# A change to a kernel

A Trainium2 kernel in raw Bass. Each change is traced through the code before it is run; then its result is given, and at the end why.

## The inputs

From the reference program:

~~~python
D_MODEL = 1024
BATCH = 1
SEQ = 512
DEPTH = 2
N_MIXERS = 3
ROPE_THETA = 500000.0
NORM_EPS = 1e-6
BLOCK = 128
NEG_INF = -1e30
SWA_HEADS = 16
SWA_KV_HEADS = 4
SWA_HEAD_DIM = D_MODEL // SWA_HEADS
SWA_GROUP = SWA_HEADS // SWA_KV_HEADS
SWA_WINDOW = 128
SWA_ROT = SWA_HEAD_DIM // 4
RWKV_HEAD_DIM = 64
RWKV_HEADS = D_MODEL // RWKV_HEAD_DIM
RWKV_DECAY_LORA = 64
RWKV_A_LORA = 64
RWKV_GATE_LORA = 160
RWKV_GN_EPS = 64e-5
MLA_HEADS = 16
MLA_NOPE = 64
MLA_ROPE = 32
MLA_V = 64
MLA_Q_LORA = 384
MLA_KV_LORA = 256
FFN_DIM = 2816
CONV_WIDTH = 3
F32 = jnp.float32
DEPTH_2 = 1
N_MEM = 256
A_HEADS = 4
A_HEAD_DIM = 64
A_V_DIM = 2 * A_HEAD_DIM
B_GROUPS = ((128, 1), (512, 4), (2048, 16))
B_HEADS_PER_GROUP = 4
B_HEAD_DIM = 128
C_HEADS = 4
C_HEAD_DIM = 128
N_BRANCHES = 3
BRANCH_WIDTH = 512
D_FF = -(-8 * D_MODEL // (3 * 256)) * 256
Q_BLOCK = 128
EPS = 1e-6
ALIBI_MAX_BIAS = 8.0
A_QK_COLS = A_HEADS * 2 * A_HEAD_DIM
A_V_COLS = A_HEADS * A_V_DIM
D_IN = sum(IN_SIZES)
def setup_inputs(seed=0):
    out = dict(first_inputs(seed))
    for name, value in second_inputs(seed + 1).items():
        if name != "x":
            out[name + "_2"] = value
    return out
def setup_inputs(seed=0):
    import zlib
    import numpy as np
    out = dict(_drawn_inputs(seed))
    spreads = {}
    factors = {'swa_q_gain': 6.419,
     'swa_k_gain': 5.587,
     'swa_sinks': 8.0,
     'rwkv_w1': 4.434,
     'rwkv_w2': 4.402,
     'rwkv_lnx_b': 7.229,
     'norm_mix_2': 4.928,
     'b_gate_2': 8.0,
     'a_q_norm_2': 8.0,
     'a_k_norm_2': 8.0,
     'a_lambda_q2_2': 44.368,
     'a_lambda_k2_2': 200.0,
     'a_subln_2': 29.43,
     'b_q_norm_2': 8.0,
     'b_k_norm_2': 8.0,
     'mem_norm_2': 8.0,
     'c_q_norm_2': 8.0,
     'c_k_norm_2': 8.0,
     'norm_ffn_2': 5.373}
    for name, (base, spread) in spreads.items():
        noise = np.random.default_rng([zlib.crc32(name.encode()), seed]).standard_normal(out[name].shape)
        drawn = base * np.exp(spread * noise) if base else spread * noise
        out[name] = __import__('jax').numpy.asarray(drawn.astype(out[name].dtype))
    for name, factor in factors.items():
        out[name] = (out[name] * factor).astype(out[name].dtype)
    return out
~~~

## The kernel

This version passes the check below. Parts that the changes do not touch are left out, as marked.

~~~python
import math
from contextlib import ExitStack
import numpy as np
import concourse.bass as bass
from concourse import mybir
F32 = mybir.dt.float32
F32R = mybir.dt.float32r
ALU = mybir.AluOpType
ACT = mybir.ActivationFunctionType
AX = mybir.AxisListType
P = 128
T = 512
D = 1024
KT = D // P
TT = T // P
FFN = 2816
FT = FFN // P
N_MEM = 256
# ... lines 19 to 23 left out
C = 64
# ... lines 25 to 78 left out
    before, upto = [], []
# ... lines 80 to 83 left out
    after = [np.where(half_ == q, i > t, i < t) for q in range(2)]
# ... lines 85 to 103 left out
CONST_SIZE = [sum(CONST_W[n] for n in s) for s in CONST_SETS]
# ... lines 105 to 110 left out
    def inc(self, ins, name):
        assert self.names[self.n % len(self.names)] == name, (name, self.names[self.n % len(self.names)])
        ins.then_inc(self.sem, 1)
        self.n += 1
    def wait(self, eng, j, name):
        eng.wait_ge(self.sem, j * len(self.names) + self.index[name] + 1)
# ... lines 117 to 119 left out
def build(nc, ctx, x_in, mem_in, w_in, vec_in, row_in, const_in, small_in, x_spill, out):
# ... lines 121 to 134 left out
    def at(off, *dims):
        n = int(np.prod(dims))
        assert off + n <= TOTAL, off + n
        v = arena[:, off:off + n]
        if len(dims) == 1:
            return v
        if len(dims) == 2:
            return v.rearrange("p (a b) -> p a b", a=dims[0])
        return v.rearrange("p (a b c) -> p a b c", a=dims[0], b=dims[1])
# ... lines 144 to 166 left out
        off = 0
# ... lines 168 to 172 left out
    def kview(buf, which, name):
        o, w = const(which, name)
        return buf[:, o:o + w]
    ident, ones, blk = (kview(kc, 0, n) for n in ("ident", "ones", "blk"))
# ... lines 177 to 179 left out
    banks = ctx.enter_context(nc.psum_tensor("banks", [P, 8 * 512], F32))
# ... lines 181 to 192 left out
    off = 0
# ... lines 194 to 197 left out
        for _, n in cut(kts):
# ... lines 199 to 216 left out
    def split_high(act, w):
# ... lines 218 to 223 left out
        act.activation(wsplit[w % SPLITS][0][:, 0:n], ring[w % RING][:, 0:n], ACT.Copy).then_inc(w_high, 1)
# ... lines 225 to 236 left out
    def unit_list():
        out_ = []
        def add(ph, **k):
# ... lines 240 to 266 left out
    NBUF = 8
# ... lines 268 to 270 left out
    M = Mem()
    M.nsq = at(NORM, 2, 512)
    M.nacc, M.nrs = at(NORM + 1024, 512), at(NORM + 1536, 512)
    o = BASE + 2 * KT * T
    M.score = at(o, NBUF, 512); o += NBUF * 512
    M.pts = at(o, 2, 512); o += 1024
    M.sq = at(o, 2, 512); o += 1024
    M.rs = at(o, 2, 512); o += 1024
    M.stmp = at(o, 2, 512); o += 1024
    M.qn = at(o, 2, 512); o += 1024
    M.t1 = at(o, 2, 512); o += 1024
    M.q = at(o, KT, T); o += KT * T
    M.k = at(o, 4, T); o += 4 * T
    M.v = at(o, TT, 256); o += TT * 256
    M.o = at(o, TT, D); o += TT * D
    kp_swa = at(o, CONST_SIZE[1]); o += CONST_SIZE[1]
    assert o <= NORM, o
    F = Mem()
    o = BASE + 2 * KT * T
    F.hid = pair(o, FT, T); o += 2 * FT * T
    F.sg = at(o, 2, 512); o += 1024
    F.stmp = at(o, 2, 512); o += 1024
    assert o <= NORM, o
    F.acc = at(NORM, 4, 512)
# ... lines 295 to 379 left out
    OUT_BANK = {"swa_o": 2, "a_o": 5, "b_o": 2, "c_o": 2}
# ... lines 381 to 400 left out
    def act_split(act, name, i, src, dst):
# ... lines 402 to 404 left out
        act.activation(dst[0], src((s0 + i) % 2), ACT.Copy).then_inc(act_high, 1)
    def dve_split(dve, name, i, src, dst):
        s0 = SG[name][0]
        dve.wait_ge(act_high, s0 + i + 1)
        dve.tensor_tensor(dst[1], src((s0 + i) % 2), dst[0].bitcast(F32), ALU.subtract).then_inc(act_low, 1)
# ... lines 410 to 422 left out
    R = Mem()
    R.k = at(XAT, KT, T)
    R.h = at(o, KT, T); R.xx = at(o + KT * T, KT, T)
    o += 2 * KT * T
    R.r = at(o, KT, T); o += KT * T
    R.v = at(o, TT, D); o += TT * D
    R.w1h = at(o, T); o += T
    R.a1h = at(o, T); o += T
    R.g1h = at(o, 2, T); o += 2 * T
    R.xv = [pair(o, KT, T), pair(o + 2 * KT * T, KT, T)]
    o += 4 * KT * T
    R.stmp = at(o, 2, T); o += 2 * T
    R.vt = at(o, T); o += T
    assert o <= TOTAL, o
    o = BASE
    R.w2 = [at(o + 2 * P * i, 2, P) for i in range(2)]
    o += 4 * P
    kp_rw = at(o, CONST_SIZE[2]); o += CONST_SIZE[2]
# ... lines 441 to 443 left out
    o = BASE + 4 * KT * T + 4 * T
    CORE = o
    R.AR, R.BK = [], []
    for i in range(2):
        R.AR.append([at(o + 1024 * d, NC, 2, C) for d in range(2)]); o += 2048
# ... lines 449 to 457 stand in the diff
    R.X = at(o, 2, C); o += P
    R.SA = at(o, 2, C); o += P
    R.S = at(o, 2, C); o += P
    R.SF = at(o, 2, C); o += P
    R.bp, R.zt = at(o, T), at(o + T, T); o += 2 * T
    R.F = [at(o + 16 * i, 2, NC) for i in range(2)]; o += 32
    R.E, R.cc, R.dd = at(o, 2, NC), at(o + 16, 2, NC), at(o + 32, 2, NC); o += 48
    R.bon = [at(o + 8 * i, 8) for i in range(2)]; o += 16
    R.m8, R.v8 = at(o, 8), at(o + 8, 8); o += 16
    assert o <= TOTAL, o
    R.g2 = at(CORE, 2, D)
    R.z = pair(CORE + 2 * D, KT, T)
    R.ztmp = at(CORE + 2 * D + 2 * KT * T, 2, T)
# ... lines 471 to 475 left out
    VARIANTS = [("rw_v", 3), ("rw_w1", 1), ("rw_r", 0), ("rw_a1", 4), ("rw_k", 2), ("rw_g1", 5)]
    N_KP = 2
    PRE_PE = ["ss", "sw0", "sa0", "sw1", "sa1"]
    PRE_ACT = ["ksq", "rn", "sw0", "sa0", "sw1", "sa1", "er0", "ea0", "ei0", "er1", "ea1", "ei1", "F"]
    PRE_DVE = ["mx", "kkn", "G0", "G1", "AR0", "AR1"]
# ... lines 481 to 493 stand in the diff
                 ("bonus_pe", BON_PE), ("bonus_dve", BON_DVE),
                 ("post_pe", POST_PE), ("post_act", POST_ACT), ("post_dve", POST_DVE),
                 ("inv_pe", INV_PE), ("inv_act", INV_ACT), ("inv_dve", INV_DVE), ("inv_pool", INV_POOL),
# ... lines 497 to 503 stand in the diff
        ch = c if d == 0 else TT - 1 - c
        return d, ch, 2 * ch + p
    w2_full = [sem(f"w2_full{i}") for i in range(2)]
    xx_ready = sem("xx_ready")
    def pe_rwkv(pe, tile, turn_values):
        for i, (name, _) in enumerate(VARIANTS):
            for k, t in enumerate(tiles_of[name]):
                def turn_last():
                    if name == "rw_v" and k:
                        turn_values("rw_v", k - 1, R.vt)
                    elif i == 1:
# ... lines 515 to 518 left out
        rp, ra, rd, rg, bp, bd, op, oa, od, p2, a2, d2, g2, pc, ac, dc, gc = steps()
        def ss(j, bank):
            ra.wait(pe, j, "ksq")
            rp.inc(pe.matmul(bank, blk, rn, start=True, stop=True), "ss")
        def lora(j, n, bank):
            d = int(n[2])
            src, i = (R.w1h, 0) if n[:2] == "sw" else (R.a1h, 1)
            pe.wait_ge(w2_full[j % 2], 16 * (j // 2 + 1))
            rp.inc(pe.matmul(bank, R.w2[j % 2][hf(d), i, :], src[hf(d), :], start=True, stop=True), n)
        def bonus(j, bank):
            bd.wait(pe, j, "rkk")
            for t in range(TT):
                mm = pe.matmul(bank[:, 2 * t:2 * t + 2], bprod[:, t * P:(t + 1) * P], half, start=True, stop=True)
            bp.inc(mm, "sum")
        def turn_y(j, n, bank):
            od.wait(pe, j, "bp" if n == "bt" else "yn")
            for t in range(TT):
                src = R.bp[:, t * P:(t + 1) * P] if n == "bt" else R.Y[j % 2][0][:, t, :, :].rearrange("p a b -> p (a b)")
                mm = pe.transpose(bank[:, t * P:(t + 1) * P], src, ident)
            op.inc(mm, n)
        def aux(i, q):
            j, slot = i // TT, 2 * (i % TT) + q
            bank = PP[1]
            if slot == 0 and j + 1 < KT:
                ss(j + 1, bank)
            elif 1 <= slot <= 4 and j + 1 < KT:
                lora(j + 1, PRE_PE[slot], bank)
            elif slot == 5:
                bonus(j, bank)
            elif slot >= 6 and j:
                turn_y(j - 1, POST_PE[slot - 6], bank)
        def aux_left(i, q):
# ... lines 551 to 555 left out
            elif slot == 5:
                bd.wait(pe, j, "bon")
            elif slot == 6 and j:
                oa.wait(pe, j - 1, "zt")
            elif slot == 7 and j:
                od.wait(pe, j - 1, "z")
        def scores(i):
            j, c = i // TT, i % TT
            AR, BK = R.AR[j % 2], R.BK[j % 2]
            if c == 0:
# ... lines 566 to 581 stand in the diff
                        d, ch, n = lane(c, q, p)
                        for h in range(2):
# ... lines 584 to 659 stand in the diff
                                   start=True, stop=True)
            pc.inc(mm, "SA")
            for h in range(2):
# ... lines 663 to 680 stand in the diff
                                   start=False, stop=True)
                if last and h == 0:
                    pc.inc(mm, "S")
            pc.inc(mm, "Y")
        eye = kview(kp_rw, 2, "eye64")
        ss(0, psum[0])
        for b, n in enumerate(PRE_PE[1:]):
            lora(0, n, psum[1 + b])
        for i in range(ITERS + 1):
            off, seq = i < ITERS, i > 0
# ... lines 691 to 734 stand in the diff
        pe.wait_ge(kp_full, 16 * N_KP)
        for j in range(KT):
            if j >= 2:
                pe.wait_ge(z_ready, j - 1)
            pe.matmul(psum[2 + j % 2][:, :], R.g2[:, 0, j * P:(j + 1) * P], R.g1h[:, 0, :], start=True, stop=False)
            pe.matmul(psum[2 + j % 2][:, :], R.g2[0:32, 1, j * P:(j + 1) * P], R.g1h[0:32, 1, :], start=False, stop=True) \
              .then_inc(sem("g_done"), 1)
    def act_rwkv(act, link, copy_tiles):
# ... lines 743 to 752 left out
        for i, (name, _) in enumerate(VARIANTS):
# ... lines 754 to 764 left out
        rp, ra, rd, rg, bp, bd, op, oa, od, p2, a2, d2, g2, pc, ac, dc, gc = steps()
        def ksq(j):
            if j:
                rd.wait(act, j - 1, "AR1")
            ra.inc(act.activation(rn, R.k[:, j, :], ACT.Square, scale=vcol("k_k", j)), "ksq")
# ... lines 770 to 782 left out
        def factor(j, n):
            if n == "F":
                ra.inc(act.activation(R.F[j % 2], R.E, ACT.Exp, bias=ZB, scale=-KAPPA), n)
                return
            d = int(n[2])
            inc, exc = G[d], sw[d]
            s = -KAPPA if d == 0 else KAPPA
            rd.wait(act, j, f"G{d}")
            if n[:2] == "er":
                i = act.activation(er[d], inc if d == 0 else exc, ACT.Exp, bias=ZB, scale=s)
            elif n[:2] == "ea":
                i = act.activation(ea[d], exc if d == 0 else inc, ACT.Exp, bias=ZB, scale=s)
            else:
                i = act.activation(ei[d], inc if d == 0 else exc, ACT.Exp, bias=ZB, scale=-s)
            ra.inc(i, n)
# ... lines 798 to 801 left out
        def shifted_bonus(j, bank):
# ... lines 803 to 805 left out
            oa.inc(act.activation(R.zt, bank, ACT.Identity, bias=vcol("lnx_b", j)), "zt")
        ksq(0)
        act.preload_act_table_set("natural_log_exp_and_others")
        norm_k(0)
        for b, n in enumerate(PRE_PE[1:]):
            sigmoid(0, n, psum[1 + b])
        for n in PRE_ACT[6:]:
            factor(0, n)
        for i in range(ITERS + 1):
# ... lines 815 to 826 stand in the diff
                for p in range(2):
# ... lines 828 to 883 stand in the diff
                outputs(1)
        rstd(KT - 1)
        shifted_bonus(KT - 1, psum[2])
        barrier(act, "gate")
        for j in range(KT):
            act_split(act, "z", j, lambda p: R.ztmp[:, p, :], R.z[j])
    def pool_rwkv(pool, advance):
# ... lines 891 to 900 left out
        for name, _ in VARIANTS:
# ... lines 902 to 908 left out
        pool.dma_start(kp_rw, const_in[:, sum(CONST_SIZE[:2]):sum(CONST_SIZE[:3])]).then_inc(kp_full, 16)
        pool.wait_ge(kp_full, 16)
        barrier(pool, "core")
        rp, ra, rd, rg, bp, bd, op, oa, od, p2, a2, d2, g2, pc, ac, dc, gc = steps()
        eye = kview(kp_rw, 2, "eye64")
# ... lines 914 to 930 left out
        def keep_state(it, q):
            j, c, st = it // TT, it % TT, 2 * it + q
            if st:
                dc.wait(pool, st - 1, "S")
            else:
                rd.wait(pool, 0, "mx")
            if c == 0 and q == 0:
                ra.wait(pool, j, "F")
# ... lines 939 to 946 left out
        for i in range(ITERS + 1):
            off, seq = i < ITERS, i > 0
            j, c = i // TT, i % TT
            more = j + 1 < KT
            if seq:
                keep_state(i - 1, 0)
            if off:
# ... lines 954 to 963 stand in the diff
                    k_a(j + 1, 0)
                if c == 2 and more:
                    k_a(j + 1, 1)
                if c == 3 and more:
                    b_k(j + 1, 0)
            if seq:
                keep_state(i - 1, 1)
            if off and c == 3 and more:
                b_k(j + 1, 1)
        barrier(pool, "gate")
        pool.dma_start(R.g2, small_in[:, 2 * D:4 * D].rearrange("p (a b) -> p a b", a=2)).then_inc(kp_full, 16)
    def dve_rwkv(dve, link, move_values):
# ... lines 976 to 984 left out
        for i, (name, mu) in enumerate(VARIANTS):
            for kt in range(KT):
# ... lines 987 to 992 left out
                dve.scalar_tensor_tensor(R.stmp[:, (SG["xv"][0] + n_) % 2, :], R.xx[:, kt, :], vcol("mu", 8 * mu + kt), h[:, kt, :],
                                         ALU.mult, ALU.add).then_inc(xv_ready, 1)
# ... lines 995 to 1001 left out
        barrier(dve, "core")
        rp, ra, rd, rg, bp, bd, op, oa, od, p2, a2, d2, g2, pc, ac, dc, gc = steps()
        lanes = kview(kp_rw, 2, "lane_mask").rearrange("p (q b) -> p q b", q=2)
        diag = kview(kp_rw, 2, "diag").rearrange("p (q b) -> p q b", q=2)
# ... lines 1006 to 1011 stand in the diff
            rp.wait(dve, j, "ss")
            rd.inc(dve.tensor_scalar(rn, bank, 1e-24, None, ALU.max), "mx")
        def kk(j):
            ra.wait(dve, j, "rn")
# ... lines 1016 to 1018 left out
        def decay_sums(j, d):
            ra.wait(dve, j, f"sw{d}")
            rd.wait(dve, j, "kkn")
            if j:
                rg.wait(dve, j - 1, "BK1")
                ra.wait(dve, j - 1, "F")
# ... lines 1025 to 1054 left out
        def y_mean(j):
            ac.wait(dve, 2 * (TT * j + TT - 1) + 1, "Y")
# ... lines 1057 to 1086 left out
        def spread(i, slot):
            j, c = i // TT, i % TT
            more, prev = j + 1 < KT, j > 0
# ... lines 1090 to 1131 left out
            elif at_ == (3, "U3") and prev:
                y_normed(j - 1)
            elif at_ == (3, "U4") and more:
                a_(j + 1, 1)
            elif at_ == (3, "U5") and prev:
                y_out(j - 1, PP[1])
            elif at_ == (3, "U6") and more:
                r_(j + 1, 1)
        for i in range(ITERS + 1):
# ... lines 1141 to 1160 stand in the diff
                for d in range(2):
                    n = lane(c_, q, d ^ q)[2]
                    s_ = dve.scalar_tensor_tensor(R.S[:, d, :], PP[d][:, P:P + C], R.F[it // TT % 2][:, d, n:n + 1], R.SF[:, d, :],
                                                  ALU.mult, ALU.add)
# ... lines 1165 to 1201 stand in the diff
        y_average(KT - 1)
        y_centre(KT - 1)
        y_square(KT - 1)
        y_var(KT - 1)
        y_normed(KT - 1)
# ... lines 1207 to 1218 left out
    def _(sp):
# ... lines 1220 to 1233 left out
    def _(pe):
        def tile(t, rhs, gate=None, mid=None):
            wait_bank(pe, t)
            for p, (b0, n) in zip(pieces_of[t], cut(kts_of[t])):
                pe.wait_ge(w_low, p + 1)
                hi, lo = wsplit[p % SPLITS]
                for b in range(n):
# ... lines 1241 to 1248 left out
                    mm = pe.matmul(dst, lo[:, c], x[0], start=False, stop=kt == kts_of[t] - 1)
                    if b == n - 1:
                        mm.then_inc(piece_done, 1)
# ... lines 1252 to 1269 left out
        def turn_values(name, f, src):
# ... lines 1271 to 1277 left out
            for q in range(src.shape[-1] // P):
                mm = pe.transpose(psum[6 + v % 2][:, q * P:(q + 1) * P], src[:, q * P:(q + 1) * P], ident)
            mm.then_inc(v_turned, 1)
        def project(names, rhs, gate=None):
            seq = [(name, f, t, N_MEM if name in ("c_k", "c_v") else T) for name in names
                   for f, t in enumerate(tiles_of[name])]
            def small(i):
                if 1 <= i <= len(seq):
                    name, f, _, width = seq[i - 1]
# ... lines 1287 to 1301 left out
        def attend(ph):
            us = units[ph]
            L = LAG[ph]
            A = att(ph)
            def scores(U):
# ... lines 1307 to 1311 left out
                if ph == "swa":
                    a = 64 * (h % 2)
                    lhs, rhs = M.q[a:a + 64, h // 2, qs], M.k[a:a + 64, h // 4, ks]
                elif ph == "a":
                    lhs, rhs = B.aq[64 * c:64 * c + 64, h, qs], B.ak[64 * c:64 * c + 64, h, ks]
                elif ph == "c":
                    lhs, rhs = B.cq[:, h, qs], B.ck[:, h, ks]
                else:
                    lhs, rhs = B.bq[:, g, qs], B.bk[:, g, ks]
                pe.matmul(psum[2 + u % 3][:, 0:U["n"] * P], lhs, rhs, start=True, stop=True).then_inc(AT_S, 1)
            def turn(U):
# ... lines 1323 to 1326 left out
                for b in range(U["n"]):
                    mm = pe.transpose(psum[5 + u % 2][:, b * P:(b + 1) * P], A.score[:, u % NBUF, b * P:(b + 1) * P], ident)
                mm.then_inc(AT_PT, 1)
            def pv(U):
# ... lines 1331 to 1334 left out
                for b in range(U["n"]):
# ... lines 1336 to 1344 left out
                    mm = pe.matmul(psum[7][:, 0:v.shape[-1]], A.pts[:, u % 2, b * P:(b + 1) * P], v,
                                   start=U["first"] and b == 0, stop=U["last"] and b == U["n"] - 1)
                mm.then_inc(AT_V, 1)
            last = {"swa": "swa_k", "a": "a_k", "c": "c_q"}.get(ph, f"b_k{ph[-1]}")
            pe.wait_ge(HN_OUT if ph == "swa" else HN_Q, hn[last] + len(tiles_of[last]))
# ... lines 1350 to 1359 left out
        def turn_out(name, src, n, after=None):
            for f in range(n):
# ... lines 1362 to 1366 left out
                for q in range(TT):
                    mm = pe.transpose(psum[OUT_BANK[name] + f % 2][:, q * P:(q + 1) * P], src(f, q), ident)
                mm.then_inc(turned, 1)
# ... lines 1370 to 1373 left out
        def ffn(L):
            name = ("ch0", "ch1", "ffn")[L]
            fm(f"up{L}", h_split, gate=lambda kt: wait_split(pe, name, kt))
            fm(f"down{L}", lambda kt: F.hid[kt], gate=lambda kt: wait_split(pe, f"hid{L}", kt))
# ... lines 1378 to 1425 left out
    def _(act):
# ... lines 1427 to 1430 left out
        def hn_tiles(name, n, group, width=T, src=None):
            h0 = hn[name]
            s = att(name)
            for i in range(n):
                H = h0 + i
                if src is None:
                    t = tiles_of[name][i]
                    wait_tile(act, t)
                    bank = bank_of(t)
                else:
                    bank = src(i)
                if H >= 2:
                    act.wait_ge(HN_ST, H - 1)
                act.activation(s.sq[:, H % 2, 0:width], bank[:, 0:width], ACT.Square).then_inc(HN_SQ, 1)
# ... lines 1445 to 1452 left out
        def copy_tiles(name, dst, func=ACT.Copy, only=None, buffers=2):
# ... lines 1454 to 1464 left out
        def square(name, j, src, width=T):
            n = NORMS.index(name)
            i = KT * n + j
            if n and name != "mem":
                act.wait_ge(x_ready, NXB[name] + j + 1)
            if i >= 2:
                act.wait_ge(N_ACC, i - 1)
            act.activation(M.nsq[:, i % 2, 0:width], src[:, j, :], ACT.Square).then_inc(N_SQ, 1)
# ... lines 1473 to 1492 left out
        def attend(ph):
            us = units[ph]
            L = LAG[ph]
# ... lines 1496 to 1529 left out
        def ffn(L):
            if L < 2:
                for n, t in enumerate(tiles_of[f"up{L}"]):
# ... lines 1533 to 1542 left out
                    if g:
# ... lines 1544 to 1547 left out
                        act.activation(F.sg[:, m % 2, :], F.acc[:, (44 * L + 2 * i) % 4, :], ACT.Silu).then_inc(sem("silu"), 1)
                        if i:
                            act_split(act, f"hid{L}", i - 1, lambda p: F.stmp[:, p, :], F.hid[i - 1])
            else:
                for n, t in enumerate(tiles_of["up2"]):
                    i = n // 2
                    advance(t)
                    if n % 2 == 0:
# ... lines 1556 to 1558 left out
                        act.activation(F.sg[:, i % 2, :], bank_of(t)[:, :], ACT.Silu).then_inc(glu_gate, 1)
# ... lines 1560 to 1593 left out
        def values(name, width=T):
            h = {"b_v1": "b0", "b_v2": "b1", "b_v3": "b2", "c_v": "b3"}.get(name)
            if h:
                act.wait_ge(AT_V, units[h][-1]["u"] + 1)
            copy_tiles(name, lambda k: (B.pts[:, (VT[name][0] + k) % 2, 0:width], P))
# ... lines 1599 to 1651 left out
    def _(pool):
        link = linker(pool, pool_chain)
        def add_square(name, j, width=T):
# ... lines 1655 to 1663 left out
            else:
                pool.wait_ge(N_ACC, i)
                pool.tensor_tensor(a, a, s, ALU.add).then_inc(N_ACC, 1)
# ... lines 1667 to 1727 left out
    def _(dve):
        link = linker(dve, dve_chain)
        def norm(name, src=xT, dst=None, tmp=None, width=T):
# ... lines 1731 to 1743 left out
        def hn_tiles(name, n, gain, dst, rope=False, width=T, src=None, after=None):
            h0 = hn[name]
            s = att(name)
            def rotate(i):
# ... lines 1748 to 1754 left out
                dve.tensor_tensor(d, d, tw, ALU.add).then_inc(HN_OUT, 1)
# ... lines 1756 to 1772 left out
        def move_values(name, dst, only=None):
# ... lines 1774 to 1783 left out
        def add_x(name):
            for k, t in enumerate(tiles_of[name]):
                wait_tile(dve, t)
                dve.tensor_tensor(xT[:, k, :], bank_of(t)[:, :], xT[:, k, :], ALU.add).then_inc(x_ready, 1)
        def attend(ph):
            us = units[ph]
            L = LAG[ph]
# ... lines 1791 to 1793 left out
            for s in range(len(us) + L + 2):
                r = s - L - 2
                if 0 <= r < len(us) and us[r]["last"]:
# ... lines 1797 to 1805 left out
                    elif ph == "a":
# ... lines 1807 to 1809 left out
                        else:
                            link(dve.tensor_tensor(ri, ri, lam, ALU.mult))
                            dve.wait_ge(AT_D, U["G"])
                            dve.scalar_tensor_tensor(B.O4[:, qb, h * P:(h + 1) * P], psum[7][:, 0:P], ri, B.tA,
                                                     ALU.mult, ALU.add).then_inc(AT_D, 1)
# ... lines 1815 to 1822 left out
                if s < len(us):
# ... lines 1824 to 1828 left out
                    if ph == "c":
                        dve.tensor_reduce(mx, bank, AX.X, ALU.max).then_inc(AT_M, 1)
                    else:
# ... lines 1832 to 1839 left out
                        dve.tensor_tensor_reduce(out=A.score[:, u % NBUF, 0:w], in0=bank, in1=bias, scale=1.0,
                                                 scalar=3 * NEG, op0=ALU.add, op1=ALU.max, accum_out=mx).then_inc(AT_M, 1)
                    if U["last"]:
# ... lines 1843 to 1848 left out
                        else:
                            a = (u - 2) % 12
                            dve.tensor_reduce(nm, mxc[:, a:a + 3], AX.X, ALU.max, negate=True).then_inc(AT_N, 1)
        def ffn(L):
# ... lines 1853 to 1855 left out
            for i in range(FT):
                tmp = F.stmp[:, (SG[f"hid{L}"][0] + i) % 2, :]
                dve_free(dve, f"hid{L}", i)
                if L < 2:
                    for g in range(2):
# ... lines 1861 to 1865 left out
                        dve.scalar_tensor_tensor(a[:, 0:T - 1], b[:, 1:T], vcol("conv_w", L * 132 + 88 + g * FT + i),
                                                 a[:, 0:T - 1], ALU.mult, ALU.add).then_inc(conv_done, 1)
# ... lines 1868 to 2018 left out
    col = lambda v: np.asarray(v).reshape(-1, P).T
    two = lambda v: np.concatenate([v, v])[:, None]
# ... lines 2021 to 2055 left out
~~~

## The check

Each version is built for the chip and then run in the instruction-level simulator with its race detector on. The run must end, and the outputs must be finite and agree with the reference within bounds. A version can fail by a data race, a semaphore race, a deadlock, NaN or inf, wrong values, a read of memory that it has not written, or a refusal by the build. The simulator fills memory that was never written with NaN and refuses most reads of bytes that still belong to an earlier tile. The race detector takes semaphore waits and drains, with what follows from them, as order. Queue order serves between TensorE's matmuls and transposes, except in the row-tile case below; on another engine it does not order a compute instruction's write after an earlier compute instruction's read, whatever the distance. It also counts as data races, when nothing orders them, two engines on one PSUM bank and 32-partition quadrant, reads included; two matmuls from different row tiles of one tiling mode into one bank and quadrant; and two Pool instructions in which different Q7 cores both read or both write the same 16 partitions, the cores being counted from each operand's start partition. A wait on an engine's compute instruction covers its earlier compute instructions. Most reads of SBUF or PSUM bytes last written under another tensor's name are refused, padding included.

## Change 1, to the kernel above

~~~diff
--- before.py
+++ after.py
@@ -449,9 +449,11 @@
         R.BK.append([[at(o + 1024 * d + 512 * i_, T) for i_ in range(2)] for d in range(2)]); o += 2048
     R.Y = [[at(o + 1024 * i + 512 * d, TT, 2, C) for d in range(2)] for i in range(2)]; o += 2048
     R.AM = [at(o + 768 * i, 2, 2, 3 * C) for i in range(2)]; o += 2 * 768
-    R.TK = [at(o + 768 * i, 2, 384) for i in range(2)]; o += 2 * 768
+    R.TK = [at(o + 512 * i, 2, 256) for i in range(2)]; o += 1024
     R.U = [at(o + 256 * i, 2, 2, C) for i in range(2)]; o += 512
     R.D = at(o, 2, 2, C); o += 256
+    R.DF = at(o, 2, C); o += P
+    R.E2, R.E4 = at(o, 2, C), at(o + P, 2, C); o += 2 * P
     R.NM = at(o, 2, 3, P); o += 768
     R.P2 = at(o, 2, 2, P); o += 512
     R.P4 = at(o, 2, 2, P); o += 512
@@ -481,13 +483,11 @@
     PRE_POOL = ["kd0", "kd1", "BK0", "BK1", "kds"]
     BON_PE, BON_DVE = ["sum"], ["rkk", "bon"]
     POST_PE, POST_ACT, POST_DVE = ["bt", "yt"], ["rstd", "zt"], ["bp", "ysum", "var", "yn", "z"]
-    two = lambda *s: [f"{n}_{h}" for n in s for h in range(2)]
-    INV_PE = ["NT", "A"] + two("S1") + ["S2_0", "U2_0", "S2_1", "U2_1", "S3_0", "U3_0", "S3_1", "U3_1"] + \
-        two("T", "U4", "Q1", "U5", "Q2", "U6")
-    INV_ACT = two("S1", "S2", "S3", "T", "Q1", "Q2")
-    INV_DVE = two("DT", "D", "M", "U2", "U3", "U4", "U5", "U6")
-    INV_POOL = two("U1")
-    SEQ_PE, SEQ_ACT, SEQ_DVE, SEQ_POOL = ["R", "SA", "S", "Y"], ["SA", "Y"], ["X", "S"], ["SF"]
+    INV_PE = ["NT", "A", "S1", "S2", "U2", "S3", "U3", "T", "U4", "Q1", "U5", "Q2", "U6"]
+    INV_ACT = ["S1", "S2", "U2", "S3", "U3", "T", "U4", "Q1", "Q2"]
+    INV_DVE = ["NM", "DF", "D", "M", "S1", "S2", "U2", "S3", "U3", "U4", "Q1", "U5", "Q2", "U6"]
+    INV_POOL = ["U1", "E2", "E4"]
+    SEQ_PE, SEQ_ACT, SEQ_DVE, SEQ_POOL = ["V", "R", "SA", "S", "Y"], ["X", "SA", "Y"], ["S"], ["SF"]
     def steps():
         return [Steps(sem("core_" + n), l) for n, l in
                 (("pre_pe", PRE_PE), ("pre_act", PRE_ACT), ("pre_dve", PRE_DVE), ("pre_pool", PRE_POOL),
@@ -497,7 +497,7 @@
                  ("seq_pe", SEQ_PE), ("seq_act", SEQ_ACT), ("seq_dve", SEQ_DVE), ("seq_pool", SEQ_POOL))]
     ITERS = KT * TT
     PI, PJ, PX, PP = psum[0:2], psum[2:4], psum[4:6], psum[6:8]
-    both_x = banks[:, 4 * 512:6 * 512].rearrange("p (h b) -> p h b", h=2)
+    both_i, both_j, both_x = (banks[:, 1024 * k:1024 * k + 1024].rearrange("p (h b) -> p h b", h=2) for k in range(3))
     hf = lambda i: slice(64 * i, 64 * i + 64)
     def lane(c, q, p):
         d = p ^ q
@@ -566,16 +566,25 @@
                 rd.wait(pe, j, "AR1")
                 rg.wait(pe, j, "BK1")
             if i:
-                a2.wait(pe, i - 1, "Q2_1")
+                a2.wait(pe, i - 1, "Q2")
+                d2.wait(pe, i - 1, "Q2")
             for q in range(2):
                 for p in range(2):
                     d, ch, n = lane(c, q, p)
                     for h in range(2):
                         mm = pe.matmul(PJ[h][hf(p), C * q:C * q + C], AR[d][hf(h), n, 0, :], BK[d][0][hf(h), C * n:C * n + C],
                                        start=True, stop=True)
+            for q in range(2):
+                for p in range(2):
+                    d, ch, n = lane(c, q, p)
+                    mm = pe.matmul(PJ[1][hf(1 - p), P + C * (1 - q):P + C * (2 - q)], BK[d][0][hf(1), C * n:C * n + C],
+                                   AR[d][hf(1), n, 0, :], start=True, stop=True)
             p2.inc(mm, "NT")
+        def lane_scores(i):
+            j, c = i // TT, i % TT
+            AR, BK = R.AR[j % 2], R.BK[j % 2]
             if i:
-                d2.wait(pe, i - 1, "U6_1")
+                d2.wait(pe, i - 1, "U6")
             for k in range(2):
                 for q in range(2):
                     for p in range(2):
@@ -584,76 +593,99 @@
                             mm = pe.matmul(PI[h][hf(p), 256 * q + P * k:256 * q + P * k + P], BK[d][k][hf(h), C * n:C * n + C],
                                            AR[d][hf(h), n, :, :].rearrange("p a b -> p (a b)"), start=True, stop=True)
             p2.inc(mm, "A")
-        def product(bank, col, lhs, rhs):
+        def product(into, col, lhs, rhs):
             for q in range(2):
+                for r in range(2):
+                    for h in range(2):
+                        mm = pe.matmul(into[h][hf(r ^ h), col + C * q:col + C * q + C], lhs(hf(r), h, q), rhs(hf(r), h, q),
+                                       start=True, stop=True)
+            return mm
+        def half_of(buf, k):
+            return lambda r, h, q: buf[r, h, k, C * q:C * q + C]
+        def square(i, s):
+            if s == 1:
+                d2.wait(pe, i, "D")
+                m, mt = (lambda r, h, q: R.D[r, h, q, :]), half_of(R.NM, 0)
+            else:
+                a2.wait(pe, i, f"S{s - 1}")
+                d2.wait(pe, i, f"S{s - 1}")
+                src = R.P2 if s == 2 else R.P4
+                m, mt = half_of(src, 0), half_of(src, 1)
+            if s < 3:
+                product(PJ, 0, mt, m)
+                mm = product(PJ, P, m, mt)
+            else:
+                mm = product(PJ, 0, m, mt)
+            p2.inc(mm, f"S{s}")
+        def grow(i, s):
+            u = lambda r, h, q: R.U[i % 2][r, h, q, :]
+            if s == 2:
+                d2.wait(pe, i, "M")
+                g2.wait(pe, i, "U1")
+                g2.wait(pe, i, "E2")
+                lhs = lambda r, h, q: R.E2[r, q, :] if h else R.P2[r, 0, 1, C * q:C * q + C]
+            elif s == 3:
+                d2.wait(pe, i, "U2")
+                a2.wait(pe, i, "U2")
+                g2.wait(pe, i, "E4")
+                lhs = lambda r, h, q: R.E4[r, q, :] if h else R.P4[r, 0, 1, C * q:C * q + C]
+            elif s == 4:
+                a2.wait(pe, i, "S3")
+                d2.wait(pe, i, "S3")
+                a2.wait(pe, i, "U3")
+                d2.wait(pe, i, "U3")
+                lhs = lambda r, h, q: R.D[r, h, q, :]
+            else:
+                a2.wait(pe, i, f"Q{s - 4}")
+                d2.wait(pe, i, f"Q{s - 4}")
+                lhs, u = half_of(R.P2, 1), half_of(R.P2, 0)
+            p2.inc(product(PI, 0, lhs, u), f"U{s}")
+        def merge(i, m):
+            u = lambda r, h, q: R.U[i % 2][r, h, q, :]
+            if m == 1:
+                a2.wait(pe, i, "T")
+                a2.wait(pe, i, "U4")
+                d2.wait(pe, i, "U4")
+            else:
+                d2.wait(pe, i, "U5")
+            product(PJ, 0, half_of(R.NM, m), u)
+            p2.inc(product(PJ, P, u, lambda r, h, q: eye[r, :]), f"Q{m}")
+        def tokens(i):
+            j, c = i // TT, i % TT
+            a2.wait(pe, i, "S3")
+            d2.wait(pe, i, "S3")
+            for d in range(2):
+                ch = lane(c, 0, d)[1]
+                for k in range(2):
+                    mm = pe.transpose(PJ[d][:, P * k:P * k + P], R.BK[j % 2][d][k][:, ch * P:(ch + 1) * P], ident)
+            p2.inc(mm, "T")
+        def read_values(it, q):
+            c, st = it % TT, 2 * it + q
+            if st:
+                ac.wait(pe, st - 1, "Y")
+            for h in range(2):
                 for p in range(2):
-                    mm = pe.matmul(bank[hf(p), col + C * q:col + C * q + C], lhs(hf(p), q), rhs(hf(p), q), start=True, stop=True)
-            return mm
-        def half_of(buf, h, k):
-            return lambda r, q: buf[r, h, k, C * q:C * q + C]
-        def square(i, h, s):
-            if s == 1:
-                d2.wait(pe, i, f"D_{h}")
-                m, mt = (lambda r, q: R.D[r, h, q, :]), half_of(R.NM, h, 0)
-            else:
-                a2.wait(pe, i, f"S{s - 1}_{h}")
-                src = R.P2 if s == 2 else R.P4
-                m, mt = half_of(src, h, 0), half_of(src, h, 1)
-            if s < 3:
-                product(PJ[h], 0, mt, m)
-                mm = product(PJ[h], P, m, mt)
-            else:
-                mm = product(PJ[h], 0, m, mt)
-            p2.inc(mm, f"S{s}_{h}")
-        def grow(i, h, s):
-            u = lambda r, q: R.U[i % 2][r, h, q, :]
-            if s == 2:
-                d2.wait(pe, i, f"M_{h}")
-                g2.wait(pe, i, f"U1_{h}")
-                lhs = half_of(R.P2, h, 1)
-            elif s == 3:
-                d2.wait(pe, i, f"U2_{h}")
-                lhs = half_of(R.P4, h, 1)
-            elif s == 4:
-                d2.wait(pe, i, f"U3_{h}")
-                lhs = lambda r, q: R.D[r, h, q, :]
-            else:
-                a2.wait(pe, i, f"Q{s - 4}_{h}")
-                lhs, u = half_of(R.P2, h, 1), half_of(R.P2, h, 0)
-            p2.inc(product(PI[h], 0, lhs, u), f"U{s}_{h}")
-        def merge(i, h, m):
-            u = lambda r, q: R.U[i % 2][r, h, q, :]
-            if m == 1:
-                a2.wait(pe, i, f"T_{h}")
-            d2.wait(pe, i, f"U{m + 3}_{h}")
-            product(PJ[h], 0, half_of(R.NM, h, m), u)
-            p2.inc(product(PJ[h], P, u, lambda r, q: eye[r, :]), f"Q{m}_{h}")
-        def tokens(i, h):
-            j, c = i // TT, i % TT
-            a2.wait(pe, i, f"S3_{h}")
-            ch = lane(c, 0, h)[1]
-            for k in range(2):
-                pe.transpose(PJ[h][:, P * k:P * k + P], R.BK[j % 2][h][k][:, ch * P:(ch + 1) * P], ident)
-            v = lambda r, q: R.v[r, lane(c, q, r.start // 64)[1], j * P + C * h:j * P + C * h + C]
-            p2.inc(product(PJ[h], 2 * P, lambda r, q: R.AM[i % 2][r, h, q, C:2 * C], v), f"T_{h}")
+                    mm = pe.matmul(PX[h][hf(p), 0:C], R.AM[it % 2][hf(p), h, q, C:2 * C], values(it, c, q, p, h),
+                                   start=True, stop=False)
+            pc.inc(mm, "V")
         def read_state(it, q):
             j, c, st = it // TT, it % TT, 2 * it + q
             if st:
                 dc.wait(pe, st - 1, "S")
-                ac.wait(pe, st - 1, "Y")
+            pc.wait(pe, st, "V")
             for k in range(2):
                 for p in range(2):
                     d, ch, n = lane(c, q, p)
                     for h in range(2):
                         mm = pe.matmul(PX[h][hf(p), C * k:C * k + C], R.AR[j % 2][d][hf(h), n, k, :], R.S[hf(h), d, :],
-                                       start=True, stop=k == 0)
+                                       start=k == 1, stop=k == 0)
             pc.inc(mm, "R")
         def values(it, c, q, p, h):
             return R.v[hf(p), lane(c, q, p)[1], it // TT * P + C * h:it // TT * P + C * h + C]
         def solve(it, q):
             c, st = it % TT, 2 * it + q
-            d2.wait(pe, it, "U6_1")
-            dc.wait(pe, st, "X")
+            d2.wait(pe, it, "U6")
+            ac.wait(pe, st, "X")
             for h in range(2):
                 for p in range(2):
                     mm = pe.matmul(PP[0][hf(p), C * h:C * h + C], R.U[it % 2][hf(p), h, q, :], R.X[hf(p), h, :],
@@ -663,18 +695,20 @@
                 for p in range(2):
                     pe.matmul(PX[h][hf(p), C:2 * C], R.AM[it % 2][hf(p), h, q, 2 * C:3 * C], values(it, c, q, p, h),
                               start=False, stop=False)
-        def advance_state(it, q):
+        def push_state(it, q):
             c, st = it % TT, 2 * it + q
             ac.wait(pe, st, "SA")
-            last = c == TT - 1 and q == 1
-            for k in (() if last else (1, 0)):
+            if c == TT - 1 and q == 1:
+                return
+            for k in (1, 0):
                 for h in range(2):
                     for d in range(2):
                         g = d ^ q
                         mm = pe.matmul(PP[d][hf(h), P:P + C], R.TK[it % 2][hf(g), d, P * k + C * h:P * k + C * h + C],
                                        values(it, c, q, g, h) if k else R.SA[hf(g), h, :], start=k == 1, stop=k == 0)
-            if not last:
-                pc.inc(mm, "S")
+            pc.inc(mm, "S")
+        def outputs(it, q):
+            last = it % TT == TT - 1 and q == 1
             for h in range(2):
                 for p in range(2):
                     mm = pe.matmul(PX[h][hf(p), C:2 * C], R.AM[it % 2][hf(p), h, q, 0:C], R.SA[hf(p), h, :],
@@ -691,44 +725,51 @@
             if off:
                 scores(i)
             if seq:
+                read_values(i - 1, 0)
+            if off:
+                lane_scores(i)
+            if seq:
                 read_state(i - 1, 0)
             if off:
-                aux(i, 0)
-                square(i, 0, 1)
-                square(i, 1, 1)
+                square(i, 1)
             if seq:
                 solve(i - 1, 0)
             if off:
-                for s in (2, 3):
-                    for h in range(2):
-                        square(i, h, s)
-                        grow(i, h, s)
+                aux(i, 0)
+                square(i, 2)
+                grow(i, 2)
                 aux_left(i, 0)
             if seq:
-                advance_state(i - 1, 0)
+                push_state(i - 1, 0)
             if off:
-                tokens(i, 0)
-                tokens(i, 1)
-                grow(i, 0, 4)
-                grow(i, 1, 4)
+                square(i, 3)
+                grow(i, 3)
+            if seq:
+                outputs(i - 1, 0)
+            if off:
+                tokens(i)
+            if seq:
+                read_values(i - 1, 1)
+            if off:
+                grow(i, 4)
             if seq:
                 read_state(i - 1, 1)
             if off:
                 aux(i, 1)
-                for h in range(2):
-                    merge(i, h, 1)
-                for h in range(2):
-                    grow(i, h, 5)
+                merge(i, 1)
             if seq:
                 solve(i - 1, 1)
             if off:
-                for h in range(2):
-                    merge(i, h, 2)
-                for h in range(2):
-                    grow(i, h, 6)
+                grow(i, 5)
                 aux_left(i, 1)
             if seq:
-                advance_state(i - 1, 1)
+                push_state(i - 1, 1)
+            if off:
+                merge(i, 2)
+            if seq:
+                outputs(i - 1, 1)
+            if off:
+                grow(i, 6)
         turn_y(KT - 1, "bt", psum[2])
         turn_y(KT - 1, "yt", psum[3])
         barrier(pe, "gate")
@@ -815,12 +856,16 @@
             off, seq = i < ITERS, i > 0
             j, c = i // TT, i % TT
             more = j + 1 < KT
-            def ev(name, h, dst, n):
-                p2.wait(act, i, f"{name}_{h}")
-                a2.inc(act.activation(dst, PJ[h][:, 0:n], ACT.Copy), f"{name}_{h}")
+            flat = lambda v: v.rearrange("p a b -> p (a b)")
+            def ev(name, src, dst):
+                p2.wait(act, i, name)
+                a2.inc(act.activation(dst, src, ACT.Copy), name)
+            def rhs(q):
+                pc.wait(act, 2 * (i - 1) + q, "R")
+                ac.inc(act.activation(R.X, both_x[:, :, 0:C], ACT.Copy), "X")
             def solved(q):
                 pc.wait(act, 2 * (i - 1) + q, "SA")
-                ac.inc(act.activation(R.SA.rearrange("p a b -> p (a b)"), PP[0][:, 0:P], ACT.Copy), "SA")
+                ac.inc(act.activation(flat(R.SA), PP[0][:, 0:P], ACT.Copy), "SA")
             def outputs(q):
                 it = i - 1
                 pc.wait(act, 2 * it + q, "Y")
@@ -828,56 +873,58 @@
                     d, ch, n = lane(it % TT, q, p)
                     o_ = act.activation(R.Y[it // TT % 2][d][hf(p), ch, :, :], both_x[hf(p), :, C:2 * C], ACT.Copy)
                 ac.inc(o_, "Y")
-            flat = lambda v: v.rearrange("p a b -> p (a b)")
+            if off and c == 0 and more:
+                ksq(j + 1)
+            if seq:
+                rhs(0)
             if off:
-                if c == 0 and more:
-                    ksq(j + 1)
-                for h in range(2):
-                    ev("S1", h, flat(R.P2[:, h, :, :]), 256)
+                ev("S1", PJ[0][:, 0:256], flat(R.P2[:, 0, :, :]))
+            if seq:
+                solved(0)
+            if off:
                 if c == 1 and more:
                     sigmoid(j + 1, "sa0", PP[1])
                 if c == 2 and more:
                     sigmoid(j + 1, "sa1", PP[1])
                 if c == 3 and j:
                     shifted_bonus(j - 1, PP[1])
-            if seq:
-                solved(0)
-            if off:
-                for h in range(2):
-                    ev("S2", h, flat(R.P4[:, h, :, :]), 256)
+                ev("S2", PJ[0][:, 0:256], flat(R.P4[:, 0, :, :]))
+                ev("U2", PI[1][:, 0:P], flat(R.U[i % 2][:, 1, :, :]))
                 if c == 3 and more:
                     factor(j + 1, "er1")
-                for h in range(2):
-                    ev("S3", h, flat(R.D[:, h, :, :]), P)
+                ev("S3", PJ[0][:, 0:P], flat(R.D[:, 0, :, :]))
+                ev("U3", PI[1][:, 0:P], flat(R.U[i % 2][:, 1, :, :]))
                 if c == 0 and more:
                     norm_k(j + 1)
                 if c == 2 and more:
                     factor(j + 1, "er0")
+            if seq:
+                outputs(0)
+            if off:
+                ev("T", both_j[:, :, 0:256], R.TK[i % 2])
+                ev("U4", PI[1][:, 0:P], flat(R.U[i % 2][:, 1, :, :]))
+                if c == 2 and more:
+                    factor(j + 1, "ea0")
                 if c == 3 and more:
                     factor(j + 1, "ea1")
             if seq:
-                outputs(0)
+                rhs(1)
             if off:
-                for h in range(2):
-                    ev("T", h, R.TK[i % 2][:, h, :], 384)
-                if c == 2 and more:
-                    factor(j + 1, "ea0")
                 if c == 3 and more:
                     factor(j + 1, "ei1")
-                    factor(j + 1, "F")
-                for h in range(2):
-                    ev("Q1", h, flat(R.P2[:, h, :, :]), 256)
                 if c == 0 and more:
                     sigmoid(j + 1, "sw0", PP[1])
                 if c == 1 and more:
                     sigmoid(j + 1, "sw1", PP[1])
+                ev("Q1", PJ[0][:, 0:256], flat(R.P2[:, 0, :, :]))
             if seq:
                 solved(1)
             if off:
                 if c == 2 and more:
                     factor(j + 1, "ei0")
-                for h in range(2):
-                    ev("Q2", h, flat(R.P2[:, h, :, :]), 256)
+                if c == 3 and more:
+                    factor(j + 1, "F")
+                ev("Q2", PJ[0][:, 0:256], flat(R.P2[:, 0, :, :]))
                 if c == 2 and j:
                     rstd(j - 1)
             if seq:
@@ -954,10 +1001,15 @@
                 if c == 0 and j + 2 < KT:
                     rp.wait(pool, j, "sa1")
                     load_w2(j + 2)
-                for h in range(2):
-                    d2.wait(pool, i, f"D_{h}")
-                    g2.inc(pool.tensor_tensor(R.U[i % 2][:, h, :, :], R.D[:, h, :, :],
-                                              eye.unsqueeze(1).to_broadcast([P, 2, C]), ALU.add), f"U1_{h}")
+                d2.wait(pool, i, "D")
+                pool.tensor_tensor(R.U[i % 2][:, 0, :, :], R.D[:, 0, :, :], eye.unsqueeze(1).to_broadcast([P, 2, C]), ALU.add)
+                for q in range(2):
+                    u_ = pool.tensor_tensor(R.U[i % 2][:, 1, q, :], R.DF[:, 1 - q, :], eye, ALU.add)
+                g2.inc(u_, "U1")
+                for s, src, dst in ((1, R.P2, R.E2), (2, R.P4, R.E4)):
+                    d2.wait(pool, i, f"S{s}")
+                    g2.inc(pool.tensor_tensor(dst, src[:, 1, 1, :].rearrange("p (q b) -> p q b", q=2),
+                                              eye.unsqueeze(1).to_broadcast([P, 2, C]), ALU.add), f"E{2 * s}")
                 if c == 0:
                     k_sum(j)
                 if c == 1 and more:
@@ -1006,6 +1058,7 @@
         below = const(2, "diag_t")[0]
         below = kp_rw[:, below:below + 3 * P].rearrange("p (m b) -> p m b", m=3)
         reset = kview(kp_rw, 2, "reset")
+        eye = kview(kp_rw, 2, "eye64")
         c8 = lambda v: v.rearrange("p (c t) -> p c t", c=NC)
         flat = lambda v: v.rearrange("p a b -> p (a b)")
         def floor_k(j, bank):
@@ -1141,20 +1194,22 @@
             off, seq = i < ITERS, i > 0
             j, c = i // TT, i % TT
             more = j + 1 < KT
+            us = R.U[i % 2].rearrange("p h q b -> p h (q b)")
             def add_u(s):
-                for h in range(2):
-                    p2.wait(dve, i, f"U{s}_{h}")
-                    u = flat(R.U[i % 2][:, h, :, :])
-                    d2.inc(dve.tensor_tensor(u, PI[h][:, 0:P], u, ALU.add), f"U{s}_{h}")
-            def add_values(q):
-                it = i - 1
-                pc.wait(dve, 2 * it + q, "R")
-                dc.inc(dve.tensor_tensor(R.X, both_x[:, :, 0:C], R.TK[it % 2][:, :, 2 * P + C * q:2 * P + C * q + C], ALU.add), "X")
+                p2.wait(dve, i, f"U{s}")
+                d2.inc(dve.tensor_tensor(us[:, 0, :], PI[0][:, 0:P], us[:, 0, :], ALU.add), f"U{s}")
+            def add_both(s):
+                p2.wait(dve, i, f"U{s}")
+                d2.inc(dve.tensor_tensor(us, both_i[:, :, 0:P], us, ALU.add), f"U{s}")
+            def ev(name, dst):
+                p2.wait(dve, i, name)
+                d2.inc(dve.tensor_copy(dst, PJ[1][:, 0:256]), name)
             def new_state(q):
                 it = i - 1
                 st, c_ = 2 * it + q, it % TT
                 gc.wait(dve, st, "SF")
                 if c_ == TT - 1 and q == 1:
+                    pc.wait(dve, st, "R")
                     dc.inc(dve.memset(R.S, 0.0), "S")
                     return
                 pc.wait(dve, st, "S")
@@ -1165,37 +1220,37 @@
                 dc.inc(s_, "S")
             if off:
                 p2.wait(dve, i, "NT")
-                for h in range(2):
-                    d2.inc(dve.tensor_tensor(R.NM[:, h, :, :], PJ[h][:, 0:P].unsqueeze(1).to_broadcast([P, 3, P]), below, ALU.mult),
-                           f"DT_{h}")
+                d2.inc(dve.tensor_tensor(R.NM, both_j[:, :, 0:P].unsqueeze(2).to_broadcast([P, 2, 3, P]),
+                                         below.unsqueeze(1).to_broadcast([P, 2, 3, P]), ALU.mult), "NM")
+                d2.inc(dve.tensor_tensor(flat(R.DF), PJ[1][:, P:2 * P], flat(diag), ALU.mult), "DF")
                 p2.wait(dve, i, "A")
-                four = [PI[h].rearrange("p (q b) -> p q b", q=2) for h in range(2)]
-                for h in range(2):
-                    d2.inc(dve.tensor_tensor(R.D[:, h, :, :], four[h][:, :, 0:C], diag, ALU.mult), f"D_{h}")
-            if seq:
-                add_values(0)
-            if off:
-                for h in range(2):
-                    d2.inc(dve.tensor_tensor(R.AM[i % 2][:, h, :, :], four[h][:, :, C:4 * C], lanes, ALU.mult), f"M_{h}")
+                four = banks[:, 0:1024].rearrange("p (h q b) -> p h q b", h=2, q=2)
+                d2.inc(dve.tensor_tensor(R.D, four[:, :, :, 0:C], diag.unsqueeze(1).to_broadcast([P, 2, 2, C]), ALU.mult), "D")
+                d2.inc(dve.tensor_tensor(R.AM[i % 2], four[:, :, :, C:4 * C],
+                                         lanes.unsqueeze(1).to_broadcast([P, 2, 2, 3 * C]), ALU.mult), "M")
+                ev("S1", flat(R.P2[:, 1, :, :]))
                 spread(i, "M")
+                ev("S2", flat(R.P4[:, 1, :, :]))
                 add_u(2)
                 spread(i, "U2")
-                add_u(3)
             if seq:
                 new_state(0)
             if off:
+                p2.wait(dve, i, "S3")
+                d2.inc(dve.tensor_tensor(R.D[:, 1, :, :], PJ[1][:, 0:P].rearrange("p (q b) -> p q b", q=2),
+                                         eye.unsqueeze(1).to_broadcast([P, 2, C]), ALU.add), "S3")
+                add_u(3)
                 spread(i, "U3")
                 add_u(4)
                 spread(i, "U4")
-            if seq:
-                add_values(1)
-            if off:
-                add_u(5)
+                ev("Q1", flat(R.P2[:, 1, :, :]))
                 spread(i, "U5")
-                add_u(6)
+                add_both(5)
             if seq:
                 new_state(1)
             if off:
+                ev("Q2", flat(R.P2[:, 1, :, :]))
+                add_both(6)
                 spread(i, "U6")
         y_bonus(KT - 1)
         y_mean(KT - 1)
~~~

### Trace

1. The diff in order.
 - Buffers: R.TK shrinks to [2, 256] per slot; R.DF, R.E2 and R.E4 are added.
 - Step lists: the per-h names merge; NM, DF, V, E2, E4 appear; X moves from DVE to ACT.
 - `both_i` and `both_j` view banks 0-1 and 2-3.
 - PE: a second NT group into PJ[1] columns 128:256; `lane_scores` split off; `product` sends half r to half r^h; `read_values` feeds PX; `advance_state` becomes `push_state` plus `outputs`; the loop is reordered.
 - ACT: evacuates bank 0 of each pair, U2/U3/U4 from PI[1], T, and X.
 - Pool: U1 from D and DF, then E2 and E4.
 - DVE: batched NM/D/M, bank 1 evacuations, S3 with identity added, `add_both`.

2. Space: TK saves 512 words, DF and E2/E4 add 128 + 256. The total falls by 128 words.

3. Do the increments follow the lists, which `inc` asserts? PE issues NT, A, S1, S2, U2, S3, U3, T, U4, Q1, U5, Q2, U6, matching INV_PE. ACT issues S1, S2, U2, S3, U3, T, U4, Q1, Q2. DVE issues NM, DF, D, M, S1, S2, U2, S3, U3, U4, Q1, U5, Q2, U6. Pool issues U1, E2, E4. The sequence lists run V, R, SA, S, Y on PE and X, SA, Y on ACT. For c = 3, q = 1 `push_state` returns before S, and `outputs` increments S at `last and h == 0`, before Y. All agree.

4. Does the half swap for h = 1 keep the lanes? D and NM of lane (p, q) sit in half p, slot q. S1 moves P2 to half 1-p, S2 moves P4 to p, S3 moves D to 1-p. U1 must sit at 1-p: NT writes `PJ[1][hf(1 - p), P + C * (1 - q)...]`, the mask at (1-p, 1-q) belongs to the same d since (1-p)^(1-q) = p^q, and Pool puts `R.DF[:, 1 - q, :]` into slot q. U2 (E2 and U at 1-p) lands at p, U3 (E4 at p) at 1-p, U4 (D at 1-p) at p. Q1 reads NM and U at p and writes P2 at 1-p; U5 returns to p, where `add_both` adds U in place; Q2/U6 repeat this. `solve` reads `R.U[...][hf(p), h, q, :]`, where it lies.

5. Is the plain copy of PI[1] right where h = 0 adds U? E2 and E4 are the transposed power plus `eye`, and DVE's S3 adds `eye` to D[:, 1], so the product already contains U. U5 and U6 use unmodified powers and `add_both`. The values hold.

6. Row tiles: do two write one bank and quadrant without order? Within `product`, bank 0 half x comes from row half x and bank 1 half x from row half 1-x, each from one tile only. Both NT groups use `hf(1)` for PJ[1]. Entering S1 from NT, PE waits D, after NM and DF have read PJ. Entering U2 from A, it waits M. T waits S3 of both readers, Q1 waits T. In PX, V uses rows hf(p) and R rows hf(h), which differ for p != h; `pc.wait(pe, st, "V")` separates them. Then `solve` waits X, after R, and the next V waits Y. Each transition is closed by a semaphore.

7. Accumulation bits in PX. V has start=True on columns 0:64, R with k = 0 has start False and adds; then k = 1 starts on 64:128. By the Trainium skill's PSUM page that start clears bits over the whole bank in those quadrants but not data. All k = 0 products were issued earlier in the loop, and afterwards only columns 64:128 are added to. The sum equals the old R plus TK values.

8. PSUM readers against PE. S2 and S3 wait `S{s-1}` from ACT and DVE; U3 waits U2 from both; U4 waits S3 and U3 from both; Q1 waits T and U4; U5 waits Q1 from both, so Q2's write to PJ is safe; U6 waits Q2. The next NT waits Q2 twice, and A waits U6. ACT and DVE read different banks of PI or PJ whenever they can overlap. In PX only ACT now reads, and PE touches it again after X or Y. PP[1]: aux follows `read_state`, which waits the previous S; `aux_left` precedes each push. Some `aux_left` branches are left out.

9. SBUF hazards. Pool's E2 read of P2[:, 1, 1] against DVE's Q1 write: PE's U2 waits E2 and DVE waits Q1. E2 overwritten at i+1: Pool waits S1, issued by PE after the old U2. ACT's S3 write of D[:, 0] against Pool's U1 read: PE passed g2 U1 before S3. DF at i+1: DVE waits NT, issued after PE's U1 wait. U in `add_both(5)`: U4 from ACT and DVE was awaited by Q1, which precedes U5, so even the same-engine read is ordered. For U6, Q2 waits U5.

10. R.S at the cleared last step: the DVE-side X, which followed R, is gone. `pc.wait(dve, st, "R")` replaces it, and `gc.wait SF` covers Pool's read. R.X and R.SA are rewritten after R or SA of the current step, so after the older PE reads. U, AM and TK alternate by i % 2; slot i-2's last reads precede the PE steps awaited in i.

11. Deadlock. At i = 0 no sequence code runs; PE needs only D, S1, and so on. At a middle i, PE's V needs the former Y; ACT stands at `rhs(0)` until R, which needs the former S; solve then needs X; SA precedes ACT's S2. aux now stands after solve, and DVE's `spread(i, "M")` stands between S1 and S2. Can `aux_left(i, 0)`, before push and now also before `square(i, 3)`, wait on something later? In the old order DVE's U3 spread followed `new_state`, which needed push, so those readers lie in M or U2; DVE reaches both with only M, S1, S2 and U2 done, already issued by PE. `aux_left(i, 1)` follows U5, and DVE's U5 spread now precedes `add_both(5)`. Factor F moves past `solved(1)`; its first Pool user is the next chunk's `keep_state`. The remaining spread slots, including any M entry depending on Pool work behind E4, are left out. At i = ITERS, only sequence code remains and V to Y chains normally.

12. Operand legality: the batched DVE inputs have three free dims ([2, 3, 128], [2, 2, 192]) with one PSUM tensor each, and Pool touches only SBUF. ACT's T copies [2, 256] to [2, 256]. Pool operands all start at partition 0, so cores keep their partitions. DVE `eye` is a kp_rw view, read after the core barrier.

13. Weighing: no fault emerged. The riskiest new access is the V-to-R accumulation in PX across row tiles, closed by `pc.wait(pe, st, "V")` and by start only at k = 1. The residual doubt is the unseen spread slots and possible old names in omitted lines. The forecast is a pass.

Verdict before the run: it passes the check (chance of passing: 82 in 100).

### Result

The version passed the check.

## Why change 1 passed

A near version failed with a data race:

~~~text
RaceCondition: Single-core race (core 0)
WRITE(arena_49) without proper synchronization with prior op READ(arena_49) which is PE instruction #9974, but this WRITE is only synchronized with PE instructions through #9959.
Prior Instruction I-13067 :  PE Matmult out=[dt.float32@banks_set+264256:[[4096, 64], [1, 64]]] in=[dt.float32@arena_49_set+51232:[[53168, 64], [1, 64]], dt.float32@arena_49_set+40288:[[53168, 64], [1, 64]]] start_tensor_calc=True stop_tensor_calc=False tile_size=(64, 64) tile_position=(0, 64) 
Current Instruction I-30886 : DVE Memset wait:S[core_seq_pool]>=64 out=[dt.float32@arena_49_set+51232:[[53168, 128], [1, 128]]] mode=Const constant=0  update:S[core_seq_dve]++1
~~~

From that version to this one:

~~~diff
--- before.py
+++ after.py
@@ -1210,4 +1210,5 @@
                 gc.wait(dve, st, "SF")
                 if c_ == TT - 1 and q == 1:
+                    pc.wait(dve, st, "R")
                     dc.inc(dve.memset(R.S, 0.0), "S")
                     return
~~~

Moving X from DVE to ACT removed `add_values`, whose `pc.wait(dve, 2 * it + q, "R")` had ordered DVE behind PE's reads of R.S. On steps with `c_ == TT - 1 and q == 1`, `new_state` returns before `pc.wait(dve, st, "S")`, so the memset of R.S would otherwise rest mainly on `gc.wait(dve, st, "SF")`. Pool's SF step, in its printed waits, waits for the previous S, not for the current R. The new line `pc.wait(dve, st, "R")` closes this.

The near version lacks only that line. Its message names DVE's memset, waiting for `S[core_seq_pool]>=64`: SF of st = 63, so it = 31, c = 3, q = 1. The prior read has start true, stop false, and tile position (0, 64): the R product of `read_state` with k = 1, h = 0, p = 1, d = 0, reading R.S. Earlier clears were covered by chance: `add_both(5)` waits for U5, which PE issues after `read_state(i - 1, 1)`. At i = ITERS = 32 no U5 exists, so only the last clear was exposed. The rule comes from the check's text and the message: a semaphore wait, or what follows from waits and drains, must order a write after another engine's earlier read.

On a chip. No chip run of this version is shown, and a pass in the simulator leaves that open.

The trace in hindsight. The forecast was right, and step 10 decided it: it saw that the DVE-side X wait was gone and named `pc.wait(dve, st, "R")` as its replacement, the very line the near version lacks. Yet step 13 ranked the V-to-R accumulation in PX as riskiest; the near run shows the R.S clear was the tight place. Step 10 also did not note that U5 covers every clear but the last. Step 5 misnames the operands of U5 and U6: by then R.P2 holds the Q1 or Q2 products (NM with U, and U transposed), not powers; its conclusion stands, since `add_both` adds U for both h. Step 1's "bank 0 of each pair" holds for PJ but not for PI, whose bank 0 is read by DVE's `add_u`. Step 11 rested on left-out spread, `aux_left` and Pool lines, as it and step 8 said; the pass settles its deadlock doubt in the simulator, and step 13's doubt about old names in omitted lines.

To carry over. When a step moves to another engine, list what its wait also ordered on the old engine, and check early-return branches in the final loop trip, where waits of the overlapped next iteration no longer run.
